# A change to a kernel

A Trainium2 kernel in raw Bass. Each change is traced through the code before it is run; then its result is given, and at the end why.

## The inputs

From the reference program:

~~~python
D_MODEL = 2048
BATCH = 1
SEQ = 256
DEPTH = 1
DEC_BATCH = 8
DEC_SEQ = 4
PAST_LEN = 1024
PAGE_SIZE = 128
HEAD_DIM_A = 128
N_HEADS_A = D_MODEL // 256
C_A = N_HEADS_A * HEAD_DIM_A
IDX_HEADS = 8
IDX_DIM = 64
TOPK_MAX = 256
Q_BLOCK = 32
HEAD_B = 64
N_HEADS_B = D_MODEL // 128
C_B = N_HEADS_B * HEAD_B
D_DECAY = 64
D_AAA = 64
D_GATE = 160
LNX_EPS = 64e-5
D_FF = -(-8 * D_MODEL // (3 * 256)) * 256
ROPE_THETA = 500000.0
ROPE_FRACTION = 4
NORM_EPS = 1e-6
COLS_A = [C_A, C_A, C_A, IDX_HEADS * IDX_DIM, IDX_DIM, IDX_HEADS, D_MODEL, D_MODEL]
COLS_B = [C_B, C_B, C_B, D_DECAY, D_AAA, D_GATE]
N_IN_A = 3 * C_A + IDX_HEADS * IDX_DIM + IDX_DIM + IDX_HEADS + 2 * D_MODEL
N_IN_B = 3 * C_B + D_DECAY + D_AAA + D_GATE
kernel_name = 'hybrid_dsa_rwkv7_decoder_step'
~~~

The reference program's inputs, by name, type and shape:

~~~text
x_prompt: float32 [1, 256, 2048]
x_sample: float32 [8, 4, 2048]
cache_k: float32 [1, 80, 128, 8, 128]
cache_v: float32 [1, 80, 128, 8, 128]
cache_kidx: float32 [1, 80, 128, 64]
state_wkv: float32 [1, 8, 16, 64, 64]
state_shift: float32 [1, 8, 2048]
page_table: int32 [8, 8]
g_mix: float32 [1, 2048]
w_in: float32 [1, 2048, 11112]
mu_b: float32 [1, 3360]
w0: float32 [1, 1024]
w2: float32 [1, 64, 1024]
a0: float32 [1, 1024]
a2: float32 [1, 64, 1024]
g2: float32 [1, 160, 1024]
k_k: float32 [1, 1024]
k_a: float32 [1, 1024]
r_k: float32 [1, 16, 64]
lnx_w: float32 [1, 1024]
lnx_b: float32 [1, 1024]
w_pa: float32 [1, 1024, 2048]
w_pb: float32 [1, 1024, 2048]
w_o: float32 [1, 2048, 2048]
g_ffn: float32 [1, 2048]
w_gate: float32 [1, 2048, 5632]
w_up: float32 [1, 2048, 5632]
w_down: float32 [1, 5632, 2048]
g_final: float32 [2048]
~~~

## The kernel

This version passes the check below. Parts that the changes do not touch are left out, as marked.

~~~python
from contextlib import ExitStack
import numpy as np
import concourse.bass as bass
from concourse import mybir
F32 = mybir.dt.float32
I32 = mybir.dt.int32
ALU = mybir.AluOpType
ACT = mybir.ActivationFunctionType
AX = mybir.AxisListType
P = 128
DM, SEQ, NB, NS, PAST, PAGE = 2048, 256, 8, 4, 1024, 128
NSAMP = NB * NS
NT = SEQ + NSAMP
NX = NT + NB
KT = DM // P
HA, DH = 8, 128
IH, IDIM = 8, 64
HB, DB = 16, 64
CT = HB * DB // P
DFF = 5632
FT = DFF // P
FQ = FT // 4
NPG = PAST // PAGE
CH = 32
NCH = SEQ // CH
TOPK_P, TOPK_S = 64, 256
POOL = (NB * NPG) + (NB * NPG) // 4
EPS, LNX_EPS = 1e-6, 64e-5
SCALE = DH ** -0.5
WI_SCALE = IH ** -0.5 * IDIM ** -0.5
NEG, TAKEN = -1e30, -3e38
E_HALF = float(np.exp(-0.5))
U_SMALL, U_RKV, U_IDX, U_QKV, U_GA, U_MIX, U_O, U_FF = 0, 3, 27, 33, 57, 73, 105, 121
U_DOWN = U_FF + 2 * FT
U_END = U_DOWN + 4 * KT
CONST = {}
# ... lines 37 to 43 left out
NCONST = _at
PRM = {}
# ... lines 46 to 50 left out
NPRM = _at
def constants():
    c = np.zeros((P, NCONST), np.float32)
    def put(name, a):
        at, w = CONST[name]
        c[: a.shape[0], at:at + a.shape[1]] = a
# ... lines 57 to 59 left out
    pos = np.concatenate([np.arange(SEQ), np.tile(PAST + np.arange(NS), NB)]).astype(np.float32)
    for name, d, reps in (("A", DH, 1), ("I", IDIM, 2)):
# ... lines 62 to 73 left out
        put("cos" + name, np.tile(cos, (reps, 1)))
        put("sin" + name, np.tile(sin, (reps, 1)))
    s, t = np.arange(CH)[:, None], np.arange(CH)[None, :]
    put("gmask", np.tile(np.concatenate([s < t, s <= t], 1).astype(np.float32), (4, 1)))
    q, k = np.arange(SEQ)[:, None], np.arange(SEQ)[None, :]
    put("negtri", np.where(k > q, NEG, 0.0).reshape(2, P, SEQ).transpose(1, 0, 2).reshape(P, -1))
    b, tt = np.arange(NSAMP) // NS, np.arange(NSAMP) % NS
# ... lines 81 to 86 left out
    put("pick", np.tile(np.eye(NSAMP), (4, 1)))
    put("keep", np.tile((np.arange(SEQ) % CH != 0).astype(np.float32), (P, 1)))
    return c
def program(nc, wst, wdn, xT, cst_d, prm_d, lora_d, kT_d, v_d, ki_d, wkv_d, pt_d, o_y, o_k, o_v, o_ki, o_wkv,
            o_shift, o_wkvs):
    with ExitStack() as ctx:
        def sb(name, shape, dt=F32):
            return ctx.enter_context(nc.sbuf_tensor(name, shape, dt))
        sems = {}
        def sem(name):
            if name not in sems:
                sems[name] = ctx.enter_context(nc.semaphore(name))
            return sems[name]
        cst, prm = sb("cst", [P, NCONST]), sb("prm", [P, NPRM])
        ring = sb("ring", [P, 4, KT, P])
        hT = sb("hT", [P, KT, NX])
        ar = sb("arena", [P, 35520])
        ptab = sb("ptab", [1, NB * NPG], I32)
        small = sb("small", [P, 1420])
        def c_(name):
            at, w = CONST[name]
            return cst[:, at:at + w]
        def p_(name, j, n=1):
            at, w = PRM[name]
            return prm[:, at + j:at + j + n]
        def area(at, *shape):
            n = int(np.prod(shape))
            v = ar[:, at:at + n]
            if len(shape) == 2:
                v = v.rearrange("p (a b) -> p a b", b=shape[1])
            if len(shape) == 3:
                v = v.rearrange("p (a b c) -> p a b c", b=shape[1], c=shape[2])
            return v
        R, K, VP = area(0, CT, NT), area(2304, CT, NT), area(4608, CT, CH + NT)
        V = VP[:, :, CH:]
        AA, DEC, KK, BV = area(7168, CT, NT), area(9472, CT, NT), area(11776, CT, NT), area(14080, CT, NT)
        ARt, BKt = area(16384, NCH, CT, 64), area(20480, NCH, CT, 64)
        Q, KA, VA = area(24576, HA, NT), area(26880, HA, NT), area(29184, HA, NT)
        QK = area(24576, 2 * HA, NT)
        QI, KI, WI = area(31488, 4, NT), area(32640, NT), area(32928, NT)
        IDXT = area(31488, 5, NT)
        YT = area(33216, CT, NT)
        RSTD = area(33216, NT)
        XT = area(16384, KT, NT)
        SQ = area(24576, KT, NT)
        PV = area(20480 + 1024, 2, NT)
        LORA = area(20480 + 1024 + 2 * NT, 1024)
        SW = area(20480 + 2048 + 2 * NT, NT)
        DIF = area(20480 + 2048 + 3 * NT, NT)
        RK = area(0, 2 * CT, NT)
        LAST = area(16384 + 4608, KT, 1 + NB)
        ROPI, ROPT = area(0, 2, NT), area(22528, 2, NT)
        D0, D1 = area(16384, CT, SEQ), area(16384 + SEQ * CT, CT, SEQ)
        PD, PI = area(24576, CT, SEQ), area(26880, CT, SEQ)
        RW = area(29184, 2, HB * DB)
        SCP = area(0, 2, SEQ)
        SCS = area(512, PAST + NS)
        RL = area(1540, PAST + NS)
        RL2 = area(1540, 2, SEQ)
        SC4 = area(2568, PAST + NS)
        KIB = area(16384, 2, PAST)
        sm_at = [0]
        def sml(*shape):
            n = int(np.prod(shape))
            v = small[:, sm_at[0]:sm_at[0] + n]
            sm_at[0] += n
            if len(shape) == 2:
                v = v.rearrange("p (a b) -> p a b", b=shape[1])
            if len(shape) == 3:
                v = v.rearrange("p (a b c) -> p a b c", b=shape[1], c=shape[2])
            return v
        SG = sml(2, NT)
        MP = sml(2, SEQ)
        ps = [ctx.enter_context(nc.psum_tensor(f"ps{i}", [P, 512], F32)) for i in range(8)]
        rows_d = nc.dram_tensor("sample_rows", (6, NSAMP, HB * DB), F32)
        arbk_d = nc.dram_tensor("chunk_ar_bk", (2, NCH, P, CT * 64), F32)
        gram_d = nc.dram_tensor("gram", (NCH, P, CT * 64), F32)
        inv_d = nc.dram_tensor("inverse", (NCH, 2, CH, CT, CH), F32)
        sc_d = nc.dram_tensor("sample_scores", (NSAMP, PAST + NS), F32)
        yrow_d = nc.dram_tensor("sample_y", (NSAMP, HB * DB), F32)
        WR, WS = sml(2, IH), sml(NSAMP)
        QS, WSB = sml(2, NSAMP), sml(2, NS)
        M8 = sml(3, 8)
        PC = sml(CT, NCH)
        ROWMAX, ROWSUM = sml(2, 1), sml(2, 1)
        GS = area(24576, 2, CT * 64)
        GL, TI, TMP = area(18432, CH, CH), area(19456, CH, CH), area(20480, CH, CH)
        SAR, SBK = area(16384, CT, 64), area(16896, CT, 2, 64)
        SGR, STI = area(17920, CT, 64), area(18432, CT, CH)
        SV = area(18688, CT, 2, 64)
        UV, XS, BR = area(19712, CT, 64), area(20224, CT, 64), area(20736, CT, 64)
        ST = area(22528, CT, 64)
        RP, RD = 48, 16
        S2, TA = area(9472, RP, DB), area(12544, RP, DB)
        S3, TB = area(2304, RD, DB), area(3328, RD, DB)
        SR = area(31488, 6, NS, 64)
        SY, SA, SB = area(15616, NS, 64), area(15872, RP), area(15936, RD)
        YR = area(22528 + 512, HB * DB)
        GA = area(0, KT, NT)
        OA = area(4608, HA, NT)
        VR = area(2304, 2, HA * DH)
        VS = area(29184, HA * DH)
        G2 = area(9472, 2, 1024)
        YM, YD, Y2 = area(11520, CT, NT), area(13824, CT, NT), area(11520, CT, NT)
        PS_, PP = area(16384, 2, SEQ), area(16896, 2, SEQ)
        PT = area(17408, 2, 2, P)
        KP, VG = area(7168, NPG, HA * P), area(7168 + 8192, NPG, HA * P)
        QZ = area(23552, HA * 36)
        QZH = area(23552, HA, NSAMP)
        SEL, PICK = area(23840, NSAMP), area(23872, NSAMP)
        MXC, NMR, NMX = area(23904, 1), area(23905, NSAMP), area(23937, 1)
        SUMC, RCP = area(23938, 1), area(23939, 1)
        MSK0 = area(21248, 4, 2 * P + NSAMP)
        MSK = area(30208, 4, 2 * P + NSAMP)
        ER, PTS = area(31488, 2 * P + NSAMP), area(31776, 3, P)
        OR = area(32160, HA * DH)
        MIXT = area(16384, KT, NT)
        XR = area(20992, KT, NT)
        SGB, T1, T2 = area(25600, 2, NT), area(26176, 2, NT), area(26752, 2, NT)
        SQ2 = area(0, KT, NT)
        ACTT = area(7168, FT, NT)
        SIL = area(0, 2, NT)
        X1 = area(20992, KT, NT)
        block = ctx.enter_context(nc.Block())
        class Chain:
            def __init__(self, eng, name):
                self.eng, self.sem, self.n, self.off = eng, sem(name), 0, 0
            def __call__(self, ins):
                ins.then_inc(self.sem, 1)
                self.n += 1
                self.eng.wait_ge(self.sem, self.off + self.n)
            def enter(self, turn, per):
                self.n0, self.per, self.off = self.n, per, turn * per
            def leave(self, turns):
                assert self.n - self.n0 == self.per, (self.n - self.n0, self.per)
                self.n, self.off = self.n0 + self.per * turns, 0
        def settle(eng):
            eng.sem_inc(sem("settled"), 1)
        def bc(a, shape):
            return a.unsqueeze(len(a.shape)).broadcast_to(shape)
        def recurrence(tt, ch, t, state, tmp, sums, r0, n, total):
            shape = [P, n, DB]
            def row(a):
                return SR[:, a, bass.ds(t, 1), :].broadcast_to(shape)
# ... lines 231 to 241 left out
        def _(sp):
            sp.dma_start(XT, xT[:, :, 0:NT]).then_inc(sem("x_in"), 16)
            sp.dma_start(cst[:, :], cst_d).then_inc(sem("const_in"), 16)
            sp.dma_start(prm[:, :], prm_d).then_inc(sem("const_in"), 16)
            sp.dma_start(hT[:, :, NT:NX], xT[:, :, NT:NX]).then_inc(sem("const_in"), 16)
            sp.dma_start(ptab[:, :], pt_d).then_inc(sem("const_in"), 16)
            sp.dma_start(LORA, lora_d[0]).then_inc(sem("lora_in"), 16)
            def unit(slot, u):
                sp.dma_start(ring[:, slot].rearrange("p k c -> p (k c)"),
                             wst[bass.ds(u, 1)].rearrange("a p n -> p (a n)")).then_inc(sem(f"w_in{slot}"), 16)
            def down_unit(slot, u):
                sp.dma_start(ring[:, slot].rearrange("p k c -> p (k c)")[:, 0:FQ * P],
                             wdn[bass.ds(u, 1)].rearrange("a p n -> p (a n)")).then_inc(sem(f"w_in{slot}"), 16)
            def units(a, b, load, shift=0):
                turns = (b - a) // 4
                if turns:
                    with sp.Fori(0, turns) as i:
                        for s in range(4):
                            sp.wait_ge(sem("unit_read"), i * 4 + (a + s - 3))
                            load((a + s) % 4, i * 4 + (a + s - shift))
                for u in range(a + 4 * turns, b):
                    sp.wait_ge(sem("unit_read"), u - 3)
                    load(u % 4, u - shift)
            for u in range(4):
                unit(u, u)
            units(4, U_GA + 12, unit)
            def k_page(b, p):
                page = sp.value_load(ptab[0:1, bass.ds(b * NPG + p, 1)], min_val=0, max_val=POOL - 1)
                sp.dma_start(KP[:, p], kT_d[bass.ds(page, 1)].rearrange("a p n -> p (a n)")).then_inc(
                    sem(f"k_in{p // 4}"), 16)
            def v_page(b, p):
                page = sp.value_load(ptab[0:1, bass.ds(b * NPG + p, 1)], min_val=0, max_val=POOL - 1)
                sp.dma_start(VG[:, p], v_d[bass.ds(page, 1)].rearrange("a p n -> p (a n)")).then_inc(
                    sem(f"v_in{p // 4}"), 16)
            sp.wait_ge(sem("ob_done"), CT // 2)
            for p in range(NPG):
                k_page(0, p)
            sp.wait_ge(sem("oa_prompt"), 2 * HA)
            sp.wait_ge(sem("wkv_out"), 16)
            for p in range(NPG):
                v_page(0, p)
            with sp.Fori(0, NB - 1) as b:
                sp.wait_ge(sem("ss_done"), b + 1)
                settle(sp)
                for p in range(NPG):
                    k_page(b + 1, p)
                sp.wait_ge(sem("pv_done"), b + 1)
                settle(sp)
                for p in range(NPG):
                    v_page(b + 1, p)
            units(U_GA + 20, U_DOWN, unit)
            units(U_DOWN, U_END, down_unit, U_DOWN)
            sp.wait_ge(sem("y_done"), 1)
            sp.dma_start(o_y, SQ2).then_inc(sem("y_out"), 16)
            sp.wait_ge(sem("y_out"), 16)
            for name, n in (("shift_out", 1), ("v_out", 1), ("k_out", 1), ("ki_out", 1), ("wkv_out", 1),
                            ("wkvs_out", 2)):
                sp.wait_ge(sem(name), 16 * n)
        @block.tensor
        def _(pe):
            mm, tr = nc.tensor.matmul, nc.tensor.transpose
            ident, ones, blk = c_("ident"), c_("ones"), c_("blk")
            def arrived(u0, s, i):
                pe.wait_ge(sem(f"w_in{(u0 + s) % 4}"), i * 16 + 16 * ((u0 + s) // 4 + 1))
            def tile(u0, s, i, rhs, n, k0=0, k1=KT):
                u = i * 4 + (u0 + s)
                if k0 == 0:
                    arrived(u0, s, i)
                    pe.wait_ge(sem("bank_free"), u + 1)
                slot, out = (u0 + s) % 4, ps[(u0 + s) % 2][:, 0:n]
                for k in range(k0, k1):
                    ins = mm(out, ring[:, slot, k, :], rhs(k), start=(k == 0), stop=(k == KT - 1))
                if k1 == KT:
                    ins.then_inc(sem("unit_read"), 1)
            def tiles(u0, u1, rhs, n):
                pe.wait_ge(sem("bank_free"), u0 + 2)
                turns = (u1 - u0) // 4
                if turns > 1:
                    with pe.Fori(0, turns) as i:
                        for s in range(4):
                            tile(u0, s, i, rhs, n)
                else:
                    turns = 0
                for u in range(u0 + 4 * turns, u1):
                    tile(u, 0, 0, rhs, n)
            h_all, h_tok = (lambda k: hT[:, k, :]), (lambda k: hT[:, k, 0:NT])
            def total_squares(n, src):
                for k in range(KT):
                    if k % 4 == 0:
                        pe.wait_ge(sem("squares"), 4 * n + k // 4 + 1)
                    ins = mm(ps[7][:, 0:NT], ones, src[:, k, :], start=(k == 0), stop=(k == KT - 1))
                ins.then_inc(sem("squares_summed"), 1)
# ... lines 334 to 337 left out
            pe.wait_ge(sem("h_done"), 1)
# ... lines 339 to 491 left out
            def pscore(n):
                qt, h = n // HA, n % HA
                if n >= 2:
                    pe.wait_ge(sem("ps_out"), n - 1)
                mm(ps[2 + n % 2][:, 0:SEQ], Q[:, h, qt * P:(qt + 1) * P], KA[:, h, 0:SEQ],
                   start=True, stop=True).then_inc(sem("ps_done"), 1)
            def pturn(n):
                pe.wait_ge(sem("pp_done"), n + 1)
                if n >= 2:
                    pe.wait_ge(sem("pt_out"), n - 1)
                for k in range(2):
                    ins = tr(ps[4 + n % 2][:, k * P:(k + 1) * P], PP[:, n % 2, k * P:(k + 1) * P], ident)
                ins.then_inc(sem("pt_done"), 1)
            def pvalue(n):
                qt, h = n // HA, n % HA
                pe.wait_ge(sem("pt_out"), n + 1)
                if n >= 2:
                    pe.wait_ge(sem("oa_prompt"), n - 1)
                for k in range(2):
                    ins = mm(ps[6 + n % 2][:, 0:P], VR[:, k, h * P:(h + 1) * P], PT[:, n % 2, k, :],
                             start=(k == 0), stop=(k == 1))
                ins.then_inc(sem("pv_prompt"), 1)
# ... lines 514 to 619 left out
            with pe.Fori(0, KT // 2) as i:
                for s in range(2):
# ... lines 622 to 624 left out
                    for k in range(KT):
                        ins = mm(ps[3 * s][:, 0:NT], ring[:, u0 % 4, k, :], hT[:, k, 0:NT],
                                 start=(k == 0), stop=(k == KT - 1))
                    ins.then_inc(sem("unit_read"), 1)
                    arrived(u0, 1, i)
                    for part, src in enumerate((OA, YT)):
                        for k in range(CT):
                            ins = mm(ps[3 * s + 1 + part][:, 0:NT], ring[:, (u0 + 1) % 4, part * CT + k, :],
                                     src[:, k, :], start=(k == 0), stop=(k == CT - 1))
                    ins.then_inc(sem("unit_read"), 1)
            pe.wait_ge(sem("mix_free"), KT + 2)
            with pe.Fori(0, KT // 4) as i:
                for s in range(4):
                    arrived(U_O, s, i)
                    pe.wait_ge(sem("o_free"), i * 4 + (s + 1))
                    for k in range(KT):
                        ins = mm(ps[s % 2][:, 0:NT], ring[:, (U_O + s) % 4, k, :], MIXT[:, k, :],
                                 start=(k == 0), stop=(k == KT - 1))
                    ins.then_inc(sem("unit_read"), 1)
            total_squares(1, SQ2)
            pe.wait_ge(sem("h_done"), 2)
            with pe.Fori(0, FT // 2) as i:
                for s in range(4):
                    arrived(U_FF, s, i)
                    if s % 2 == 0:
                        pe.wait_ge(sem("ff_free"), i * 2 + (s // 2 + 1))
                    for k in range(KT):
                        ins = mm(ps[s][:, 0:NT], ring[:, (U_FF + s) % 4, k, :], hT[:, k, 0:NT],
                                 start=(k == 0), stop=(k == KT - 1))
                    ins.then_inc(sem("unit_read"), 1)
            pe.wait_ge(sem("ff_free"), FT + 2)
            with pe.Fori(0, KT // 2) as i:
                for t in range(2):
                    pe.wait_ge(sem("down_free"), i * 2 + (t + 1))
                    for q in range(4):
                        u0 = U_DOWN + 4 * t + q
                        pe.wait_ge(sem(f"w_in{u0 % 4}"), i * 32 + 16 * (u0 // 4 + 1))
                        for k in range(FQ):
                            ins = mm(ps[t][:, 0:NT], ring[:, u0 % 4, :, :].rearrange("p k c -> p (k c)")[
                                :, k * P:(k + 1) * P], ACTT[:, q * FQ + k, :], start=(q == 0 and k == 0),
                                stop=(q == 3 and k == FQ - 1))
                        ins.then_inc(sem("unit_read"), 1)
            total_squares(2, SQ2)
        @block.scalar
        def _(act):
            fn = nc.scalar.activation
            ch = Chain(act, "act_chain")
            def squares(src, dst):
                for q in range(4):
                    fn(dst[:, 4 * q:4 * q + 4, :], src[:, 4 * q:4 * q + 4, :], ACT.Square).then_inc(sem("squares"), 1)
            act.wait_ge(sem("x_in"), 16)
            squares(XT, SQ)
            act.wait_ge(sem("mean_sq"), 1)
            fn(RSTD, RSTD, ACT.Sqrt).then_inc(sem("root"), 1)
            def previous(u, par):
                act.wait_ge(sem("unit_read"), u + 1)
                act.wait_ge(sem("bank_free"), u + 1)
                bank, pv = ps[par], PV[:, par, :]
                now = bank[:, SEQ:NT].rearrange("p (b t) -> p b t", t=NS)
                out = pv[:, SEQ:NT].rearrange("p (b t) -> p b t", t=NS)
                fn(pv[:, 1:SEQ], bank[:, 0:SEQ - 1], ACT.Copy).then_inc(sem("previous"), 1)
                fn(out[:, :, 1:NS], now[:, :, 0:NS - 1], ACT.Copy).then_inc(sem("previous"), 1)
                fn(out[:, :, 0:1], bank[:, NT:NX].rearrange("p (b t) -> p b t", t=1), ACT.Copy).then_inc(
                    sem("previous"), 1)
            for u in range(3):
# ... lines 690 to 696 left out
            for j in range(2 * CT):
                act.wait_ge(sem("lora"), j + 1)
                dst, bias = (DEC[:, j, :], p_("w0", j)) if j < CT else (AA[:, j - CT, :], p_("a0", j - CT))
                fn(dst, ps[2 + j % 4][:, 0:NT], ACT.Sigmoid, bias=bias).then_inc(sem("lora_out"), 1)
            act.wait_ge(sem("lora_out"), 2 * CT)
            fn(DEC, DEC, ACT.Exp, scale=-E_HALF).then_inc(sem("dec_done"), 1)
            act.wait_ge(sem("norm_out"), CT)
            fn(BV, BV, ACT.Sqrt).then_inc(sem("kk_root"), 1)
            for j in range(6):
                u = U_IDX + j
                act.wait_ge(sem("unit_read"), u + 1)
                dst = QI[:, j, :] if j < 4 else (KI if j == 4 else WI)
                fn(dst, ps[u % 2][:, 0:NT], ACT.Copy).then_inc(sem("bank_free"), 1)
            for a in range(6):
                act.wait_ge(sem("rows"), a + 1)
# ... lines 712 to 748 left out
                    act.wait_ge(sem("unit_read"), i * 4 + (U_QKV + s + 1))
# ... lines 750 to 757 left out
            def stage_b(c):
                for a in range(2):
                    act.dma_start(SBK[:, :, a, :], arbk_d[1][bass.ds(c, 1)].rearrange(
                        "a p (j n) -> p (a j) n", n=64)).then_inc(sem("sbk_in"), 16)
                for a in range(2):
                    fn(SV[:, :, a, :], VP[:, :, bass.ds(c * CH, 2 * CH)], ACT.Copy).then_inc(sem("sv_done"), 1)
            def stage_inverse(c):
                for a in range(2):
                    act.dma_start(STI[64 * a:64 * a + CH].rearrange("p a b -> p (a b)"),
                                  inv_d[bass.ds(c, 1), a].rearrange("a s j t -> s (a j t)")).then_inc(
                        sem("sti_in"), 16)
            def stage_a(c):
                act.dma_start(SAR.rearrange("p a b -> p (a b)"),
                              arbk_d[0][bass.ds(c, 1)].rearrange("a p n -> p (a n)")).then_inc(sem("sar_in"), 16)
                act.dma_start(SGR.rearrange("p a b -> p (a b)"),
                              gram_d[bass.ds(c, 1)].rearrange("a p n -> p (a n)")).then_inc(sem("sgr_in"), 16)
# ... lines 774 to 793 left out
                act.wait_ge(sem("unit_read"), n + (U_GA + 1))
# ... lines 795 to 813 left out
            for n in range(2 * HA + 2):
# ... lines 815 to 817 left out
                for j in range(4 * (n - 3), 4 * (n - 2)):
                    if n in (3, 4):
                        act.wait_ge(sem("gate"), j + 1)
                        fn(YT[:, j, :], ps[j % 2][:, 0:NT], ACT.Copy).then_inc(sem("gate_out"), 1)
                if n == 7:
                    act.wait_ge(sem("var_out"), CT)
                    fn(Y2, Y2, ACT.Sqrt).then_inc(sem("var_root"), 1)
                if n < 2 * HA:
                    act.wait_ge(sem("nmax"), n + 1)
                    fn(PS_[:, n % 2, :], PS_[:, n % 2, :], ACT.Exp, bias=ROWMAX[:, n % 2, :],
                       accum_out=ROWSUM[:, n % 2, :]).then_inc(sem("pexp"), 1)
                if n >= 2:
# ... lines 830 to 833 left out
                    fn(PT[:, m % 2, :, :], ps[4 + m % 2][:, 0:2 * P].rearrange("p (k q) -> p k q", q=P),
                       ACT.Copy).then_inc(sem("pt_out"), 1)
            def sequence(i, s):
                n = i * 4 + s
# ... lines 838 to 840 left out
                else:
                    nxt = -(i * 4 * NS) + (SEQ + 4 * NS)
                fn(QZD, Q[:, :, bass.ds(nxt, NS)], ACT.Copy, scale=SCALE).then_inc(sem("qb_done"), 1)
                act.wait_ge(sem("nmx_done"), n + 1)
                fn(ER, ps[2][:, 0:2 * P + NSAMP], ACT.Exp, bias=NMX, accum_out=SUMC).then_inc(sem("ex_done"), 1)
                act.wait_ge(sem("unit_read"), n + (U_GA + 9))
                fn(GA[:, bass.ds(n + 8, 1), :].rearrange("p a n -> p (a n)"), ps[(U_GA + s) % 2][:, 0:NT],
                   ACT.Copy).then_inc(sem("bank_free"), 1)
                slot = (U_GA + 12 + s) % 4
                act.dma_start(ring[:, slot].rearrange("p k c -> p (k c)"),
                              wst[bass.ds(i * 4 + (U_GA + 12 + s), 1)].rearrange("a p n -> p (a n)")).then_inc(
                    sem(f"w_in{slot}"), 16)
                act.wait_ge(sem("pv_done"), n + 1)
                fn(OR[:, 512:], ps[6][:, :], ACT.Copy).then_inc(sem("or_done"), 1)
            act.wait_ge(sem("oa_prompt"), 2 * HA)
            act.wait_ge(sem("qz_zero"), 1)
            act.sem_inc(sem("ex_done"), 1)
            QZD = QZ.rearrange("p (h x) -> p h x", x=36)[:, :, 0:NS]
            fn(QZD, Q[:, :, SEQ:SEQ + NS], ACT.Copy, scale=SCALE).then_inc(sem("qb_done"), 1)
            with act.Fori(0, 2) as i:
                for s in range(4):
                    sequence(i, s)
            act.wait_ge(sem("qb_done"), NB + 1)
            with act.Fori(0, KT // 2) as i:
                for s in range(2):
                    act.wait_ge(sem("mix_free"), i * 2 + (s + 1))
                    fn(T1[:, s, :], GA[:, bass.ds(i * 2 + s, 1), :].rearrange("p a n -> p (a n)"),
                       ACT.Sigmoid).then_inc(sem("gates"), 1)
                    act.wait_ge(sem("unit_read"), i * 4 + (U_MIX + 2 * s + 1))
                    fn(SGB[:, s, :], ps[3 * s][:, 0:NT], ACT.Sigmoid).then_inc(sem("gates"), 1)
            act.wait_ge(sem("o_free"), 2 + KT)
            squares(X1, SQ2)
            act.wait_ge(sem("mean_sq"), 2)
            fn(RSTD, RSTD, ACT.Sqrt).then_inc(sem("root"), 1)
            act.wait_ge(sem("h_done"), 2)
            with act.Fori(0, FT // 2) as i:
                for t in range(2):
                    act.wait_ge(sem("ff_free"), i * 2 + (t + 1))
                    act.wait_ge(sem("unit_read"), i * 4 + (U_FF + 2 * t + 1))
                    fn(SIL[:, t, :], ps[2 * t][:, 0:NT], ACT.Silu).then_inc(sem("silu"), 1)
            act.wait_ge(sem("down_free"), 2 + KT)
            squares(X1, SQ2)
            act.wait_ge(sem("mean_sq"), 3)
            fn(RSTD, RSTD, ACT.Sqrt).then_inc(sem("root"), 1)
        @block.vector
        def _(dve):
            tt, ts, stt, cp, red = (nc.vector.tensor_tensor, nc.vector.tensor_scalar, nc.vector.scalar_tensor_tensor,
                                    nc.vector.tensor_copy, nc.vector.tensor_reduce)
            ch = Chain(dve, "dve_chain")
            def inv_rms(n):
                dve.wait_ge(sem("squares_summed"), n + 1)
                ts(RSTD, ps[7][:, 0:NT], 1.0 / DM, EPS, ALU.mult, ALU.add).then_inc(sem("mean_sq"), 1)
                dve.wait_ge(sem("root"), n + 1)
                ch(nc.vector.reciprocal(RSTD, RSTD))
            def normed(dst, src, g, k):
                return stt(dst[:, k, 0:NT], src[:, k, :], p_(g, k), RSTD, ALU.mult, ALU.mult)
            ch(nc.vector.memset(PV[:, :, 0:1], 0.0))
            ch(nc.vector.memset(VP[:, :, 0:CH], 0.0))
            ch(nc.vector.memset(QS, 0.0))
            dve.wait_ge(sem("const_in"), 64)
            inv_rms(0)
            for k in range(KT):
                ch(normed(hT, XT, "g_mix", k))
            ch(cp(LAST[:, :, 0:1], hT[:, :, SEQ - 1:SEQ]))
            cp(LAST[:, :, 1:], hT[:, :, SEQ:NT].rearrange("p k (b t) -> p k b t", t=NS)[:, :, :, NS - 1]).then_inc(
                sem("h_done"), 1)
            def mix(u, par, dst, rows=P):
                dve.wait_ge(sem("previous"), u * 3 + 3)
                dve.wait_ge(sem("bank_free"), u + 2)
                bank = ps[par][:, 0:NT]
                ch(tt(DIF, PV[:, par, :], bank, ALU.subtract))
                mu = prm[:, bass.ds(u + PRM["mu"][0], 1)]
                stt(dst, DIF[0:rows], mu[0:rows], bank[0:rows], ALU.mult, ALU.add).then_inc(sem("bank_free"), 1)
            def flat(a):
                return a.rearrange("p a n -> p (a n)")
            mix(0, 0, SW)
# ... lines 917 to 932 left out
            for j in range(CT):
                dve.wait_ge(sem("norm"), j + 1)
                ts(BV[:, j, :], ps[2 + j % 4][:, 0:NT], 1e-24, None, ALU.max).then_inc(sem("norm_out"), 1)
            dve.wait_ge(sem("kk_root"), 1)
            ch(nc.vector.reciprocal(BV, BV))
# ... lines 938 to 942 left out
            ch(tt(AA, R, K, ALU.mult))
            tt(AA, AA, bc(p_("r_k", 0, CT), full), ALU.mult).then_inc(sem("rk_done"), 1)
            dve.wait_ge(sem("dec_done"), 1)
            dve.wait_ge(sem("shift_out"), 16)
# ... lines 947 to 950 left out
            def chunks(a):
                return a[:, :, 0:SEQ].rearrange("p j (c t) -> p c j t", t=CH)
# ... lines 953 to 1000 left out
            def scores_out(b):
                dve.wait_ge(sem("sidx_sum"), b + 1)
                for half in range(2):
                    ch(cp(SC4[0:NS, half * 512:(half + 1) * 512], ps[5 + half][0:NS, :]))
                tt(SC4[0:NS, PAST:], ps[7][0:NS, 0:NS], c_("negblk")[0:NS, 0:NS], ALU.add).then_inc(sem("sc_out"), 1)
# ... lines 1006 to 1047 left out
            def reduced(x, out):
                ch(red(out, x, AX.X, ALU.add))
# ... lines 1050 to 1150 left out
            def select(b):
                tt(SEL[0:NSAMP], c_("dmask")[0:NSAMP], c_("oneseq")[0:NSAMP, bass.ds(b, 1)].broadcast_to(
                    [NSAMP, NSAMP]), ALU.mult).then_inc(sem("sel_done"), 1)
# ... lines 1154 to 1177 left out
            with dve.Fori(0, KT // 2) as i:
                ch.enter(i, 4)
                for s in range(2):
                    n = i * 2 + s
                    dve.wait_ge(sem("gates"), i * 4 + 2 * (s + 1))
                    dve.wait_ge(sem("unit_read"), i * 4 + (U_MIX + 2 * s + 2))
                    ch(tt(T1[:, s, :], T1[:, s, :], ps[3 * s + 1][:, 0:NT], ALU.mult))
                    ch(tt(T2[:, s, :], SGB[:, s, :], ps[3 * s + 2][:, 0:NT], ALU.mult))
                    tt(flat(MIXT[:, bass.ds(n, 1), :]), T1[:, s, :], T2[:, s, :], ALU.add).then_inc(
                        sem("mix_free"), 1)
            ch.leave(KT // 2)
            dve.wait_ge(sem("x_again"), 16)
            dve.sem_inc(sem("o_free"), 2)
            with dve.Fori(0, KT // 4) as i:
                for s in range(4):
                    dve.wait_ge(sem("unit_read"), i * 4 + (U_O + s + 1))
                    x = flat(X1[:, bass.ds(i * 4 + s, 1), :])
                    tt(x, x, ps[s % 2][:, 0:NT], ALU.add).then_inc(sem("o_free"), 1)
            dve.wait_ge(sem("o_free"), 2 + KT)
            inv_rms(1)
            for k in range(KT):
                ins = normed(hT, X1, "g_ffn", k)
                if k < KT - 1:
                    ch(ins)
            ins.then_inc(sem("h_done"), 1)
            dve.sem_inc(sem("ff_free"), 2)
            with dve.Fori(0, FT // 2) as i:
                for t in range(2):
                    dve.wait_ge(sem("silu"), i * 2 + (t + 1))
                    dve.wait_ge(sem("unit_read"), i * 4 + (U_FF + 2 * t + 2))
                    tt(flat(ACTT[:, bass.ds(i * 2 + t, 1), :]), SIL[:, t, :], ps[2 * t + 1][:, 0:NT],
                       ALU.mult).then_inc(sem("ff_free"), 1)
            dve.sem_inc(sem("down_free"), 2)
            with dve.Fori(0, KT // 2) as i:
                for t in range(2):
                    dve.wait_ge(sem("unit_read"), i * 8 + (U_DOWN + 4 * t + 4))
                    x = flat(X1[:, bass.ds(i * 2 + t, 1), :])
                    tt(x, x, ps[t][:, 0:NT], ALU.add).then_inc(sem("down_free"), 1)
            dve.wait_ge(sem("down_free"), 2 + KT)
            inv_rms(2)
            for k in range(KT):
                ins = normed(SQ2, X1, "g_final", k)
                if k < KT - 1:
                    ch(ins)
            ins.then_inc(sem("y_done"), 1)
        @block.gpsimd
        def _(pool):
            tt = nc.gpsimd.tensor_tensor
            ch = Chain(pool, "pool_chain")
            pool.wait_ge(sem("h_done"), 1)
            pool.dma_start(o_shift, LAST).then_inc(sem("shift_out"), 16)
            for a in range(6):
# ... lines 1230 to 1232 left out
            for a, src in enumerate((ARt, BKt)):
                pool.dma_start(arbk_d[a].rearrange("c p n -> p c n"),
                               src.rearrange("p c j n -> p c (j n)")).then_inc(sem("arbk_stored"), 16)
            pool.wait_ge(sem("rope_idx_out"), 5)
            pool.dma_start(o_ki, KI[0:IDIM, :]).then_inc(sem("ki_out"), 16)
# ... lines 1238 to 1240 left out
            def ki_pages(b, s):
                for p in range(NPG):
                    page = pool.value_load(ptab[0:1, bass.ds(b * NPG + p, 1)], min_val=0, max_val=POOL - 1)
                    pool.dma_start(KIB[:, s, p * P:(p + 1) * P], ki_d[bass.ds(page, 1)].rearrange(
                        "a p n -> p (a n)")).then_inc(sem(f"ki_in{s}"), 16)
# ... lines 1246 to 1256 left out
            def store_scores(b):
                pool.wait_ge(sem("sc_out"), b + 2)
                pool.dma_start(sc_d[bass.ds(b * NS, NS), :], SC4[0:NS, :]).then_inc(sem("sc_stored"), 16)
# ... lines 1260 to 1281 left out
            def halve(x, out):
                w = DB // 2
                while w > 1:
                    ch(tt(x[:, :, 0:w], x[:, :, 0:w], x[:, :, w:2 * w], ALU.add))
                    w //= 2
                ch(tt(out, x[:, :, 0:1], x[:, :, 1:2], ALU.add))
# ... lines 1288 to 1305 left out
            pool.dma_start(YR[0:NSAMP], yrow_d[:, :]).then_inc(sem("yrow_in"), 16)
            pool.wait_ge(sem("state"), NCH + 1)
            pool.dma_start(o_wkv, ST).then_inc(sem("wkv_out"), 16)
            pool.wait_ge(sem("oa_out"), NB + 1)
            pool.wait_ge(sem("qb_done"), NB + 1)
            pool.dma_start(XR, xT[:, :, 0:NT]).then_inc(sem("x_again"), 16)
def kernel(**inputs):
    import concourse.bacc as _bacc
    from concourse.bass_utils import run_bass_kernel_spmd as _run
    a = {k: np.asarray(v) for k, v in inputs.items()}
    f32 = np.float32
    def tiles_of(w):
        k, n = w.shape
        return w.reshape(k // P, P, n // P, P).transpose(2, 1, 0, 3).reshape(n // P, P, -1)
    def cols(v):
        return v.reshape(-1, P).T
    w_in = a["w_in"][0]
    n_in_a = w_in.shape[1] - 3360
    wa, wb = w_in[:, :n_in_a], w_in[:, n_in_a:]
    def padded(w, n):
        return np.concatenate([w, np.zeros((w.shape[0], n - w.shape[1]), f32)], 1)
# ... lines 1327 to 1350 left out
    ins = dict(wst=wst, wdn=wd, xT=xT, cst=constants(), prm=prm, lora=lora, kT=kT, v=vc, ki=kic, wkv=wkv,
               pt=a["page_table"].reshape(1, -1))
# ... lines 1353 to 1356 left out
    for name, v in ins.items():
        v = np.ascontiguousarray(v)
        arrays[f"in_{name}"] = v
        args.append(nc.dram_tensor(f"in_{name}", v.shape, mybir.dt.from_np(v.dtype), kind="ExternalInput").ap())
    for name, shape in outs.items():
        args.append(nc.dram_tensor(f"out_{name}", shape, F32, kind="ExternalOutput").ap())
# ... lines 1363 to 1376 left out
~~~

## The check

Each version is built for the chip and then run in the instruction-level simulator with its race detector on. The run must end, and the outputs must be finite and agree with the reference within bounds. A version can fail by a data race, a semaphore race, a deadlock, NaN or inf, wrong values, a read of memory that it has not written, or a refusal by the build. The simulator fills memory that was never written with NaN and refuses most reads of bytes that still belong to an earlier tile. The race detector takes semaphore waits and drains, with what follows from them, as order. Queue order serves between TensorE's matmuls and transposes, except in the row-tile case below; on another engine it does not order a compute instruction's write after an earlier compute instruction's read, whatever the distance. It also counts as data races, when nothing orders them, two engines on one PSUM bank and 32-partition quadrant, reads included; two matmuls from different row tiles of one tiling mode into one bank and quadrant; and two Pool instructions in which different Q7 cores both read or both write the same 16 partitions, the cores being counted from each operand's start partition. A wait on an engine's compute instruction covers its earlier compute instructions. Most reads of SBUF or PSUM bytes last written under another tensor's name are refused, padding included.

## Change 1, to the kernel above

~~~diff
--- before.py
+++ after.py
@@ -3,6 +3,7 @@
 import concourse.bass as bass
 from concourse import mybir
 F32 = mybir.dt.float32
+F32R = mybir.dt.float32r
 I32 = mybir.dt.int32
 ALU = mybir.AluOpType
 ACT = mybir.ActivationFunctionType
@@ -90,7 +91,9 @@
 def program(nc, wst, wdn, xT, cst_d, prm_d, lora_d, kT_d, v_d, ki_d, wkv_d, pt_d, o_y, o_k, o_v, o_ki, o_wkv,
             o_shift, o_wkvs):
     with ExitStack() as ctx:
+        offset = {}
         def sb(name, shape, dt=F32):
+            offset[name] = (nc.sbuf_base + 31) // 32 * 32
             return ctx.enter_context(nc.sbuf_tensor(name, shape, dt))
         sems = {}
         def sem(name):
@@ -204,9 +207,16 @@
         XR = area(20992, KT, NT)
         SGB, T1, T2 = area(25600, 2, NT), area(26176, 2, NT), area(26752, 2, NT)
         SQ2 = area(0, KT, NT)
-        ACTT = area(7168, FT, NT)
-        SIL = area(0, 2, NT)
         X1 = area(20992, KT, NT)
+        XF = hT[:, :, 0:NT]
+        def over(name, base, at, shape, dt=F32R):
+            return nc.alloc_sbuf_tensor_at(name, shape, dt, offset=offset[base] + 4 * at)
+        W_HI = over("weights_hi", "arena", 30208, [P, 2, KT * P])
+        W_LO = over("weights_lo", "ring", 0, [P, 4, KT * P])
+        H_HI, H_LO = over("h_hi", "arena", 25600, [P, KT, NT]), over("h_lo", "hT", 0, [P, KT, NX])
+        A_HI, A_LO = over("act_hi", "arena", 0, [P, FT, NT]), over("act_lo", "arena", FT * NT, [P, FT, NT])
+        SIL, UG = over("silu_out", "arena", 34304, [P, 2, NT], F32), over("product", "arena", 34880, [P, 2, NT], F32)
+        x1_d = nc.dram_tensor("residual", (P, KT, NT), F32)
         block = ctx.enter_context(nc.Block())
         class Chain:
             def __init__(self, eng, name):
@@ -642,27 +652,32 @@
                                  start=(k == 0), stop=(k == KT - 1))
                     ins.then_inc(sem("unit_read"), 1)
             total_squares(1, SQ2)
-            pe.wait_ge(sem("h_done"), 2)
+            def three(out, u, k, hi, lo, start, stop):
+                w = slice(k * P, (k + 1) * P)
+                mm(out, W_HI[:, (u - U_FF) % 2, w], hi, start=start, stop=False)
+                mm(out, W_HI[:, (u - U_FF) % 2, w], lo, start=False, stop=False)
+                return mm(out, W_LO[:, u % 4, w], hi, start=False, stop=stop)
             with pe.Fori(0, FT // 2) as i:
                 for s in range(4):
-                    arrived(U_FF, s, i)
+                    pe.wait_ge(sem("w_split"), i * 4 + (s + 1))
                     if s % 2 == 0:
                         pe.wait_ge(sem("ff_free"), i * 2 + (s // 2 + 1))
                     for k in range(KT):
-                        ins = mm(ps[s][:, 0:NT], ring[:, (U_FF + s) % 4, k, :], hT[:, k, 0:NT],
-                                 start=(k == 0), stop=(k == KT - 1))
+                        if s == 0 and k % 4 == 0:
+                            pe.wait_ge(sem("h_split"), k // 4 + 1)
+                        ins = three(ps[s][:, 0:NT], U_FF + s, k, H_HI[:, k, :], H_LO[:, k, 0:NT],
+                                    k == 0, k == KT - 1)
                     ins.then_inc(sem("unit_read"), 1)
             pe.wait_ge(sem("ff_free"), FT + 2)
+            pe.wait_ge(sem("act_lo"), FT + 2)
             with pe.Fori(0, KT // 2) as i:
                 for t in range(2):
                     pe.wait_ge(sem("down_free"), i * 2 + (t + 1))
                     for q in range(4):
-                        u0 = U_DOWN + 4 * t + q
-                        pe.wait_ge(sem(f"w_in{u0 % 4}"), i * 32 + 16 * (u0 // 4 + 1))
+                        pe.wait_ge(sem("w_split"), i * 8 + (2 * FT + 4 * t + q + 1))
                         for k in range(FQ):
-                            ins = mm(ps[t][:, 0:NT], ring[:, u0 % 4, :, :].rearrange("p k c -> p (k c)")[
-                                :, k * P:(k + 1) * P], ACTT[:, q * FQ + k, :], start=(q == 0 and k == 0),
-                                stop=(q == 3 and k == FQ - 1))
+                            ins = three(ps[t][:, 0:NT], U_DOWN + 4 * t + q, k, A_HI[:, q * FQ + k, :],
+                                        A_LO[:, q * FQ + k, :], q == 0 and k == 0, q == 3 and k == FQ - 1)
                         ins.then_inc(sem("unit_read"), 1)
             total_squares(2, SQ2)
         @block.scalar
@@ -868,20 +883,41 @@
                        ACT.Sigmoid).then_inc(sem("gates"), 1)
                     act.wait_ge(sem("unit_read"), i * 4 + (U_MIX + 2 * s + 1))
                     fn(SGB[:, s, :], ps[3 * s][:, 0:NT], ACT.Sigmoid).then_inc(sem("gates"), 1)
+            def high(u, i=0, per=0, n=KT * P):
+                act.wait_ge(sem(f"w_in{u % 4}"), i * (4 * per) + 16 * (u // 4 + 1))
+                fn(W_HI[:, (u - U_FF) % 2, 0:n], ring[:, u % 4].rearrange("p k c -> p (k c)")[:, 0:n],
+                   ACT.Copy).then_inc(sem("w_high"), 1)
+            high(U_FF)
+            high(U_FF + 1)
             act.wait_ge(sem("o_free"), 2 + KT)
             squares(X1, SQ2)
             act.wait_ge(sem("mean_sq"), 2)
-            fn(RSTD, RSTD, ACT.Sqrt).then_inc(sem("root"), 1)
-            act.wait_ge(sem("h_done"), 2)
+            fn(SG[:, 0, :], SG[:, 0, :], ACT.Sqrt).then_inc(sem("root"), 1)
+            for g in range(4):
+                act.wait_ge(sem("h_done"), g + 2)
+                fn(H_HI[:, 4 * g:4 * g + 4, :], hT[:, 4 * g:4 * g + 4, 0:NT], ACT.Copy).then_inc(sem("h_high"), 1)
             with act.Fori(0, FT // 2) as i:
                 for t in range(2):
+                    act.wait_ge(sem("unit_read"), i * 4 + (U_FF + 2 * t + 1))
+                    high(U_FF + 2 * t + 2, i, 4)
                     act.wait_ge(sem("ff_free"), i * 2 + (t + 1))
-                    act.wait_ge(sem("unit_read"), i * 4 + (U_FF + 2 * t + 1))
                     fn(SIL[:, t, :], ps[2 * t][:, 0:NT], ACT.Silu).then_inc(sem("silu"), 1)
+                    act.wait_ge(sem("unit_read"), i * 4 + (U_FF + 2 * t + 2))
+                    high(U_FF + 2 * t + 3, i, 4)
+                    act.wait_ge(sem("ff_free"), i * 2 + (t + 3))
+                    fn(A_HI[:, bass.ds(i * 2 + t, 1), :].rearrange("p a n -> p (a n)"), UG[:, t, :],
+                       ACT.Copy).then_inc(sem("act_high"), 1)
+            with act.Fori(0, KT // 2 - 1) as i:
+                for q in range(8):
+                    act.wait_ge(sem("unit_read"), i * 8 + (U_DOWN + q + 1))
+                    high(U_DOWN + q + 2, i, 8, FQ * P)
+            for u in range(U_END - 8, U_END - 2):
+                act.wait_ge(sem("unit_read"), u + 1)
+                high(u + 2, n=FQ * P)
             act.wait_ge(sem("down_free"), 2 + KT)
-            squares(X1, SQ2)
+            squares(XF, SQ2)
             act.wait_ge(sem("mean_sq"), 3)
-            fn(RSTD, RSTD, ACT.Sqrt).then_inc(sem("root"), 1)
+            fn(SG[:, 0, :], SG[:, 0, :], ACT.Sqrt).then_inc(sem("root"), 1)
         @block.vector
         def _(dve):
             tt, ts, stt, cp, red = (nc.vector.tensor_tensor, nc.vector.tensor_scalar, nc.vector.scalar_tensor_tensor,
@@ -889,11 +925,13 @@
             ch = Chain(dve, "dve_chain")
             def inv_rms(n):
                 dve.wait_ge(sem("squares_summed"), n + 1)
-                ts(RSTD, ps[7][:, 0:NT], 1.0 / DM, EPS, ALU.mult, ALU.add).then_inc(sem("mean_sq"), 1)
+                rstd = RSTD if n == 0 else SG[:, 0, :]
+                ts(rstd, ps[7][:, 0:NT], 1.0 / DM, EPS, ALU.mult, ALU.add).then_inc(sem("mean_sq"), 1)
                 dve.wait_ge(sem("root"), n + 1)
-                ch(nc.vector.reciprocal(RSTD, RSTD))
+                ch(nc.vector.reciprocal(rstd, rstd))
             def normed(dst, src, g, k):
-                return stt(dst[:, k, 0:NT], src[:, k, :], p_(g, k), RSTD, ALU.mult, ALU.mult)
+                return stt(dst[:, k, 0:NT], src[:, k, :], p_(g, k), RSTD if g == "g_mix" else SG[:, 0, :],
+                           ALU.mult, ALU.mult)
             ch(nc.vector.memset(PV[:, :, 0:1], 0.0))
             ch(nc.vector.memset(VP[:, :, 0:CH], 0.0))
             ch(nc.vector.memset(QS, 0.0))
@@ -1193,30 +1231,61 @@
                     dve.wait_ge(sem("unit_read"), i * 4 + (U_O + s + 1))
                     x = flat(X1[:, bass.ds(i * 4 + s, 1), :])
                     tt(x, x, ps[s % 2][:, 0:NT], ALU.add).then_inc(sem("o_free"), 1)
+            def low(u, n, at, m=KT * P):
+                dve.wait_ge(sem("w_high"), n)
+                raw = ring[:, u % 4].rearrange("p k c -> p (k c)")[:, 0:m]
+                tt(W_LO[:, u % 4, 0:m], raw, W_HI[:, at, 0:m].bitcast(F32), ALU.subtract).then_inc(sem("w_split"), 1)
+            low(U_FF, 1, 0)
+            low(U_FF + 1, 2, 1)
             dve.wait_ge(sem("o_free"), 2 + KT)
             inv_rms(1)
+            def h_low(g):
+                dve.wait_ge(sem("h_high"), g + 1)
+                tt(H_LO[:, 4 * g:4 * g + 4, 0:NT], hT[:, 4 * g:4 * g + 4, 0:NT],
+                   H_HI[:, 4 * g:4 * g + 4, :].bitcast(F32), ALU.subtract).then_inc(sem("h_split"), 1)
             for k in range(KT):
                 ins = normed(hT, X1, "g_ffn", k)
-                if k < KT - 1:
+                if k % 4 == 3:
+                    ins.then_inc(sem("h_done"), 1)
+                else:
                     ch(ins)
-            ins.then_inc(sem("h_done"), 1)
+                if k in (7, 11, 15):
+                    h_low(k // 4 - 1)
+            h_low(3)
+            dve.wait_ge(sem("x1_out"), 16)
             dve.sem_inc(sem("ff_free"), 2)
+            dve.sem_inc(sem("act_lo"), 2)
             with dve.Fori(0, FT // 2) as i:
                 for t in range(2):
+                    low(U_FF + 2 * t + 2, i * 4 + (2 * t + 3), 0)
+                    low(U_FF + 2 * t + 3, i * 4 + (2 * t + 4), 1)
                     dve.wait_ge(sem("silu"), i * 2 + (t + 1))
+                    dve.wait_ge(sem("act_lo"), i * 2 + (t + 1))
                     dve.wait_ge(sem("unit_read"), i * 4 + (U_FF + 2 * t + 2))
-                    tt(flat(ACTT[:, bass.ds(i * 2 + t, 1), :]), SIL[:, t, :], ps[2 * t + 1][:, 0:NT],
-                       ALU.mult).then_inc(sem("ff_free"), 1)
+                    tt(UG[:, t, :], SIL[:, t, :], ps[2 * t + 1][:, 0:NT], ALU.mult).then_inc(sem("ff_free"), 1)
+                    dve.wait_ge(sem("act_high"), i * 2 + (t + 1))
+                    tt(flat(A_LO[:, bass.ds(i * 2 + t, 1), :]), UG[:, t, :],
+                       flat(A_HI[:, bass.ds(i * 2 + t, 1), :]).bitcast(F32), ALU.subtract).then_inc(
+                        sem("act_lo"), 1)
             dve.sem_inc(sem("down_free"), 2)
-            with dve.Fori(0, KT // 2) as i:
+            dve.wait_ge(sem("x1_in"), 16)
+            with dve.Fori(0, KT // 2 - 1) as i:
                 for t in range(2):
+                    for q in range(4):
+                        low(U_DOWN + q + 2, i * 8 + (2 * FT + 4 * t + q + 3), q % 2, FQ * P)
                     dve.wait_ge(sem("unit_read"), i * 8 + (U_DOWN + 4 * t + 4))
-                    x = flat(X1[:, bass.ds(i * 2 + t, 1), :])
+                    x = flat(XF[:, bass.ds(i * 2 + t, 1), :])
                     tt(x, x, ps[t][:, 0:NT], ALU.add).then_inc(sem("down_free"), 1)
+            for t in range(2):
+                for u in range(U_END - 8 + 4 * t, min(U_END - 4 + 4 * t, U_END - 2)):
+                    low(u + 2, u + 3 - U_FF, u % 2 ^ 1, FQ * P)
+                dve.wait_ge(sem("unit_read"), U_END - 4 + 4 * t)
+                x = XF[:, KT - 2 + t, :]
+                tt(x, x, ps[t][:, 0:NT], ALU.add).then_inc(sem("down_free"), 1)
             dve.wait_ge(sem("down_free"), 2 + KT)
             inv_rms(2)
             for k in range(KT):
-                ins = normed(SQ2, X1, "g_final", k)
+                ins = normed(SQ2, XF, "g_final", k)
                 if k < KT - 1:
                     ch(ins)
             ins.then_inc(sem("y_done"), 1)
@@ -1309,6 +1378,11 @@
             pool.wait_ge(sem("oa_out"), NB + 1)
             pool.wait_ge(sem("qb_done"), NB + 1)
             pool.dma_start(XR, xT[:, :, 0:NT]).then_inc(sem("x_again"), 16)
+            pool.wait_ge(sem("o_free"), 2 + KT)
+            pool.dma_start(x1_d[:, :, :], X1).then_inc(sem("x1_out"), 16)
+            pool.wait_ge(sem("x1_out"), 16)
+            pool.wait_ge(sem("unit_read"), U_DOWN)
+            pool.dma_start(XF, x1_d[:, :, :]).then_inc(sem("x1_in"), 16)
 def kernel(**inputs):
     import concourse.bacc as _bacc
     from concourse.bass_utils import run_bass_kernel_spmd as _run
~~~

### Trace

1. Hunks in order.
 - `F32R` dtype alias, and an `offset` dict filled in `sb`.
 - `ACTT` and the old `SIL` go. New overlay tensors: `weights_hi` (arena 30208), `weights_lo` (ring), `h_hi` (arena 25600), `h_lo` (hT), `act_hi` (arena 0), `act_lo` (arena 12672), `silu_out` and `product` (arena 34304, 34880). `XF` is a view of hT, and `x1_d` is a DRAM tensor.
 - PE: `three` issues three float32r matmuls per k. New waits on `w_split`, `h_split`, `act_lo`; banks 0..3 as before.
 - ACT: `high` splits weights (`w_high`), activations get `h_high` and `act_high`, and the root moves to `SG[:, 0, :]`.
 - DVE: `low` and `h_low`, the residual in `XF`, increments of `w_split`, `h_split`, `act_lo`.
 - Pool: stores X1 to `x1_d`, later loads `XF` (`x1_out`, `x1_in`).

2. Overlay extents, in floats. `A_HI` is 44*288 = 12672, so 0..12672. `A_LO` is 12672..25344. `H_HI` is 16*288 = 4608, so 25600..30208. `W_HI` is 2*2048, so 30208..34304. `SIL` is 34304..34880 and `UG` 34880..35456, inside 35520. None of these overlap each other. `W_LO` has ring's exact size and `H_LO` hT's exact size. `RSTD` (33216..33504) would fall in `W_HI`; late uses are moved to `SG`. Extents close.

3. Does `A_LO` overwrite X1 (20992..25600) too early? DVE has `dve.wait_ge(sem("x1_out"), 16)` ahead of the FF loop, and the store to `x1_d` follows `o_free` 18. ACT's squares of X1 lie behind `squares_summed`, and the `normed` reads lie behind `ch` or `h_done`, which comes back through `h_high`. Ordered.

4. Does `W_HI` overwrite `YT` (33216..35520) while PE still reads it? `high(U_FF)` waits `w_in1` at 16*(121//4+1) = 496. Unit 121 is loaded after `unit_read` reaches 118, while the MIX units end at 104. PE's reads of `YT` are therefore finished, and the DMA semaphore carries that order to ACT.

5. `h_done` groups: the first phase gives 1, then k = 3, 7, 11, 15 give 2..5. ACT waits g+2 and writes `h_high` 1..4; DVE `h_low(g)` waits g+1; PE waits `h_split` k//4+1 at s = 0. DVE issues `h_low(0)` after k = 7, by which time `h_done` 2 exists. In-place hT to `H_LO` uses identical elements. No cycle.

6. FF loop, i = 0. PE waits `w_split` 1..4. `low(U_FF,1,0)` and `low(U_FF+1,2,1)` give 1 and 2. ACT at t = 0 waits `unit_read` 122, then `high(123)` into W_HI half 0, which unit 121 has released. It then does `silu`, waits `unit_read` 123, and runs `high(124)` into half 1. DVE runs `low(123,3,0)` and `low(124,4,1)`. Then UG, `ff_free` 3, ACT's wait of i*2+t+3 = 3, `act_high` 1, `act_lo` 3. Parity (u-121)%2 agrees with the `at` argument. UG reuse at turn i waits `act_lo` 2i+t+1, which is exactly the earlier use plus the initial 2. Counts close.

7. Middle trip i = 10, t = 1: `high(U_FF+4)` stands for unit 165. Its wait is 10*16 + 16*(125//4+1) = 160+512 = 672, and 165//4+1 = 42 gives 672. `low` waits `w_high` 45, and 165-121+1 = 45. Agreed.

8. Last trip i = 21, t = 1: `high(U_FF + 2 * t + 2, i, 4)` stands for unit 125+84 = 209, which is `U_DOWN` (121+88). The next `high` is unit 210. The wait for 209 is 336+512 = 848, and 53*16 = 848, so these really are the first two down units. Are they split at the right width? Both calls leave `n=KT * P` = 2048, as does `low` with `m=KT * P`.

9. What is in slot 209%4 = 1 by then? SP loads units from `U_DOWN` on by `down_unit`, which writes `[:, 0:FQ * P]`, with FQ = 11, so only floats 0..1408. Floats 1408..2048 keep older content. Unit 205 used the slot before: its DMA wrote all 2048 as `ring`, and then `low` wrote all 2048 through `W_LO[:, u % 4, 0:m]`, under the name `weights_lo`. Could another `ring` write have followed in 1408..2048? The only writer between is the short `down_unit(1, 0)`, so none.

10. ACT's read is `ring[:, u % 4].rearrange("p k c -> p (k c)")[:, 0:n]` with n = 2048. It reads 640 floats per partition through `ring` that were last written under `weights_lo`. The check refuses such a read, even though PE uses only the first 11 blocks and the numbers would not suffer. Unit 210 in slot 2, previously unit 206, repeats it, and so do DVE's two `low` calls. The later calls pass `FQ * P` and stay within the loaded part.

11. Does something come before it on every run? Float32r operands: `W_HI`, `H_HI` and the low parts are all written through float32r outputs by ACT or DVE, and the moving width is 288, under 512. The Trainium skill, on TensorE, gives 128x512 as the moving maximum for all dtypes. DVE reads the high parts bitcast to F32 under the same name. No refusal follows from the printed lines.

12. Slot reuse by DMA: the `ring` load of u waits `unit_read` u-3, so unit u-4 is fully multiplied. Its `high` and `low` precede through `w_split`. No race there.

13. Down phase: `low(U_DOWN+q+2)` waits 8i+4t+q+91, which equals the unit's index plus 1. PE waits 8i+88+4t+q+1. The tail covers u = 265..270, high and low of 267..272, with half `u % 2 ^ 1` equal to (u+2-121)%2. `XF` is loaded after `unit_read` 209, when no FF matmul still reads `H_LO`, and DVE waits `x1_in`. Every residual tile then adds under the hT name. Nothing new is found here.

14. Weighing: the waits, halves and counts printed all agree, and the omitted lines do not write the ring slot between units 205 and 209. The certain fault is the full-width split of units 209 and 210, met at the end of the FF loop on every schedule, before any later phase. It ought to stop as a read of bytes belonging to another tensor.

Verdict before the run: it reads memory that it has not written, or goes out of bounds (chance of passing: 8 in 100).

### Result

The version read memory that it had not written, or went out of bounds.

~~~text
RuntimeError: Attempt to read data for sbuf tensor ring (id: 8) accessed memory that's potentially conflicting with
  - weights_lo_50 (line 213, 
~~~

## Trying a fix

Step 10 found this fault: the refused tensor `ring` and the conflicting `weights_lo` are its 640 floats, 1408 to 2048, of units 209 and 210. The message is cut after line 213. A repair must narrow both `high` and `low` on the last trip only.

~~~diff
--- before.py
+++ after.py
@@ -897,15 +897,19 @@
                 act.wait_ge(sem("h_done"), g + 2)
                 fn(H_HI[:, 4 * g:4 * g + 4, :], hT[:, 4 * g:4 * g + 4, 0:NT], ACT.Copy).then_inc(sem("h_high"), 1)
-            with act.Fori(0, FT // 2) as i:
+            def act_turn(i, last=False):
                 for t in range(2):
                     act.wait_ge(sem("unit_read"), i * 4 + (U_FF + 2 * t + 1))
-                    high(U_FF + 2 * t + 2, i, 4)
+                    width = FQ * P if last and t == 1 else KT * P
+                    high(U_FF + 2 * t + 2, i, 4, width)
                     act.wait_ge(sem("ff_free"), i * 2 + (t + 1))
                     fn(SIL[:, t, :], ps[2 * t][:, 0:NT], ACT.Silu).then_inc(sem("silu"), 1)
                     act.wait_ge(sem("unit_read"), i * 4 + (U_FF + 2 * t + 2))
-                    high(U_FF + 2 * t + 3, i, 4)
+                    high(U_FF + 2 * t + 3, i, 4, width)
                     act.wait_ge(sem("ff_free"), i * 2 + (t + 3))
                     fn(A_HI[:, bass.ds(i * 2 + t, 1), :].rearrange("p a n -> p (a n)"), UG[:, t, :],
                        ACT.Copy).then_inc(sem("act_high"), 1)
+            with act.Fori(0, FT // 2 - 1) as i:
+                act_turn(i)
+            act_turn(FT // 2 - 1, True)
             with act.Fori(0, KT // 2 - 1) as i:
                 for q in range(8):
@@ -1256,8 +1260,9 @@
             dve.sem_inc(sem("ff_free"), 2)
             dve.sem_inc(sem("act_lo"), 2)
-            with dve.Fori(0, FT // 2) as i:
+            def dve_turn(i, last=False):
                 for t in range(2):
-                    low(U_FF + 2 * t + 2, i * 4 + (2 * t + 3), 0)
-                    low(U_FF + 2 * t + 3, i * 4 + (2 * t + 4), 1)
+                    width = FQ * P if last and t == 1 else KT * P
+                    low(U_FF + 2 * t + 2, i * 4 + (2 * t + 3), 0, width)
+                    low(U_FF + 2 * t + 3, i * 4 + (2 * t + 4), 1, width)
                     dve.wait_ge(sem("silu"), i * 2 + (t + 1))
                     dve.wait_ge(sem("act_lo"), i * 2 + (t + 1))
@@ -1268,4 +1273,7 @@
                        flat(A_HI[:, bass.ds(i * 2 + t, 1), :]).bitcast(F32), ALU.subtract).then_inc(
                         sem("act_lo"), 1)
+            with dve.Fori(0, FT // 2 - 1) as i:
+                dve_turn(i)
+            dve_turn(FT // 2 - 1, True)
             dve.sem_inc(sem("down_free"), 2)
             dve.wait_ge(sem("x1_in"), 16)
~~~

Trip 21 is peeled on ACT and DVE, so units 207 and 208 stay 2048 wide while 209 and 210 use the loaded 1408. Every semaphore count, half and slot stays the same, and PE reads only eleven blocks of a down unit. The remaining risk is a fault in the down phase or the reload of `XF`, hidden so far by the refusal; the printed counts there agree. Chance of passing: 82 in 100.

The patched version passed the check.

The pass bears out the full-width splits as the fault and shows no second one in the simulator; the patched version was not run on a chip. The patch cures the fault: the stale read is gone, with every wait and count kept. It gives up only the rolled form of one trip. "A repair must narrow both" is too strong: loading all 2048 floats of units 209 and 210 under `ring` would also remove the stale read. No run tested the ACT or DVE hunk alone.

## Why change 1 failed

The deciding rule, from the check, is that most reads of SBUF or PSUM bytes last written under another tensor's name are refused, padding included. Before the change the slot had one name, and PE read only `range(FQ)` blocks of a down unit.

On a chip (not run) the code shows no harm: the bytes hold finite leftovers, the split is ordered after the DMA, and PE reads only `range(FQ)` blocks of a down unit. Only the checker objects.

The trace in hindsight. Steps 8 to 10 decided it. Recounted: 121 + 88 = 209; the wait is 336 + 512 = 848 = 53*16; 2048 - 1408 = 640; slot 1 last held unit 205; tail splits cover units 267 to 272. The failing run did not say which instruction made the read; the pass with just these widths narrowed bears out step 10. That run stopped early, so it did not settle the down phase of step 13; the pass of the patched version, with those lines unchanged, supports steps 11 and 13 in the check only, not on a chip.

To carry over. When a loop that prefetches ahead crosses from full-width to narrower loads in a buffer overlaid by a second tensor name, compare the last trip's read width with what the newest load wrote, and ask under which name the remaining bytes were last written.
